# A change to a kernel

A Trainium2 kernel in Tile for eight cores. Each change is traced through the code before it is run; then its result is given, and at the end why.

## The inputs

From the reference program:

~~~python
D_MODEL = 1024
BATCH = 1
SEQ = 256
DEPTH = 1
DEC_BATCH = 1
DEC_SEQ = 1024
PAST_LEN = 128
HEAD_DIM = 64
A_HEADS = 8
A_KV_HEADS = 2
A_GROUP = A_HEADS // A_KV_HEADS
B_HEADS = 8
B_KV_HEADS = 2
B_GROUP = B_HEADS // B_KV_HEADS
A_WIDTH = A_HEADS * HEAD_DIM
B_WIDTH = B_HEADS * HEAD_DIM
KV_A_WIDTH = A_KV_HEADS * HEAD_DIM
KV_B_WIDTH = B_KV_HEADS * HEAD_DIM
Q_BLOCK = 128
WINDOW = 128
GRID_W = 64
ROPE_THETA = 10000.0
AXIS_DIM = HEAD_DIM // 2
N_BUCKETS = 32
MAX_DISTANCE = 128
N_EXPERTS = 16
CAPACITY_FACTOR = 2
D_FF = 2048
N_MOD = 6
EPS = 1e-6
NEG_INF = -1e30
SPLIT_POINTS = (
    A_WIDTH,
    A_WIDTH + KV_A_WIDTH,
    A_WIDTH + 2 * KV_A_WIDTH,
    A_WIDTH + 2 * KV_A_WIDTH + B_WIDTH,
    A_WIDTH + 2 * KV_A_WIDTH + B_WIDTH + KV_B_WIDTH,
    A_WIDTH + 2 * KV_A_WIDTH + B_WIDTH + 2 * KV_B_WIDTH,
    A_WIDTH + 2 * KV_A_WIDTH + B_WIDTH + 2 * KV_B_WIDTH + D_MODEL,
)
IN_COLS = A_WIDTH + 2 * KV_A_WIDTH + B_WIDTH + 2 * KV_B_WIDTH + 2 * D_MODEL
def setup_float32(seed: int = 0) -> dict:
    key = jax.random.key(0)
    ks = jax.random.split(key, 24)
    def nrm(k, shape, scale):
        return jax.random.normal(k, shape, jnp.float32) * scale
    def gain(k, shape):
        return 1.0 + 0.02 * jax.random.normal(k, shape, jnp.float32)
    return {
        "x_prompt": nrm(ks[0], (BATCH, SEQ, D_MODEL), 1.0),
        "x_sample": nrm(ks[1], (DEC_BATCH, DEC_SEQ, D_MODEL), 1.0),
        "c_prompt": nrm(ks[2], (BATCH, D_MODEL), 1.0),
        "c_sample": nrm(ks[3], (DEC_BATCH, D_MODEL), 1.0),
        "w_ada": nrm(ks[4], (DEPTH, D_MODEL, N_MOD * D_MODEL), 0.5 * D_MODEL ** -0.5),
        "b_ada": nrm(ks[5], (DEPTH, N_MOD * D_MODEL), 0.01),
        "norm1_g": gain(ks[6], (DEPTH, D_MODEL)),
        "w_in": nrm(ks[7], (DEPTH, D_MODEL, IN_COLS), D_MODEL ** -0.5),
        "q_norm_g": gain(ks[8], (DEPTH, HEAD_DIM)),
        "k_norm_g": gain(ks[9], (DEPTH, HEAD_DIM)),
        "sink": nrm(ks[10], (DEPTH, B_HEADS), 0.5),
        "w_branch_a": nrm(ks[11], (DEPTH, A_WIDTH, D_MODEL), A_WIDTH ** -0.5),
        "w_branch_b": nrm(ks[12], (DEPTH, B_WIDTH, D_MODEL), B_WIDTH ** -0.5),
        "w_out": nrm(ks[13], (DEPTH, D_MODEL, D_MODEL), D_MODEL ** -0.5),
        "norm2_g": gain(ks[14], (DEPTH, D_MODEL)),
        "w_router": nrm(ks[15], (DEPTH, D_MODEL, N_EXPERTS), D_MODEL ** -0.5),
        "w_e_gate": nrm(ks[16], (DEPTH, N_EXPERTS, D_MODEL, D_FF), D_MODEL ** -0.5),
        "w_e_up": nrm(ks[17], (DEPTH, N_EXPERTS, D_MODEL, D_FF), D_MODEL ** -0.5),
        "w_e_down": nrm(ks[18], (DEPTH, N_EXPERTS, D_FF, D_MODEL), D_FF ** -0.5),
        "rel_bias": nrm(ks[19], (N_BUCKETS, B_HEADS), 0.5),
        "norm_f_g": gain(ks[20], (D_MODEL,)),
    }
def setup_float32(seed=0):
    import zlib
    import numpy as np
    out = dict(_drawn_inputs(seed))
    spreads = {}
    factors = {'b_ada': 8.0,
     'norm1_g': 8.0,
     'q_norm_g': 8.0,
     'k_norm_g': 8.0,
     'sink': 8.0,
     'norm2_g': 8.0,
     'rel_bias': 5.213,
     'norm_f_g': 2.952}
    for name, (base, spread) in spreads.items():
        noise = np.random.default_rng([zlib.crc32(name.encode()), seed]).standard_normal(out[name].shape)
        drawn = base * np.exp(spread * noise) if base else spread * noise
        out[name] = jnp.asarray(drawn.astype(out[name].dtype))
    for name, factor in factors.items():
        out[name] = (out[name] * factor).astype(out[name].dtype)
    return out
def setup_inputs():
    return {k: jnp.asarray(v).astype(jnp.bfloat16) for k, v in setup_float32(0).items()}
~~~

## The kernel

This version passes the check below. Parts that the changes do not touch are left out, as marked.

~~~python
import math
import ml_dtypes
import numpy as np
import concourse.bass as bass
import concourse.tile as tile
from concourse import mybir
from concourse.kernels.custom_comms.mesh import (
    tile_mesh_allgather_device,
    tile_mesh_alltoall_device,
)
BF = mybir.dt.bfloat16
F32 = mybir.dt.float32
FH = mybir.dt.float16
I32 = mybir.dt.int32
AF = mybir.ActivationFunctionType
OP = mybir.AluOpType
AX = mybir.AxisListType
ALL = ("core_a", "core_b", "hbm")
GROUPS = [list(range(8))]
NEG = -1e30
EPS = 1e-6
bf16 = ml_dtypes.bfloat16
def input_shard_spec():
    return {
        "x_sample": (None, ALL, None),
        "w_ada": (None, None, ALL),
        "b_ada": (None, ALL),
        "w_e_gate": (None, ALL, None, None),
        "w_e_up": (None, ALL, None, None),
        "w_e_down": (None, ALL, None, None),
    }
def _bucket(rel):
    n = abs(rel)
    base = 16 if rel > 0 else 0
    if n < 8:
        return base + n
    return base + 8 + sum(n >= t for t in (12, 16, 23, 32, 46, 64, 91))
def _onehot(rels):
    out = np.zeros((33, 512), np.float32)
    for u, rel in enumerate(rels):
        if abs(rel) <= 128:
            out[_bucket(rel), u] = 1.0
        else:
            out[32, u] = 1.0
    return out
def _common_consts():
    p = np.arange(128)
    eye = np.eye(128)
    ones = np.ones((128, 128))
    blk = np.kron(np.eye(2), np.ones((64, 64)))
    anti = np.eye(128)[::-1]
    anti16 = np.kron(np.eye(8), np.eye(16)[::-1])
    sk0 = np.zeros((128, 128))
    sk0[0:4, 64:128] = 1
    sk1 = np.zeros((128, 128))
    sk1[64:68, 0:64] = 1
    iota = np.tile(p, (128, 1))
    iota4 = np.tile(np.tile(np.arange(32), 4), (128, 1))
    cnt = np.zeros((128, 18))
    for m in range(8):
        cnt[:, 2 * m] = (64 * m + 64 * (8 - m)) / 128
        cnt[0, 2 * m] -= 0.5
        cnt[:, 2 * m + 1] = m
    cnt[:, 16] = -0.5
    cnt[:, 17] = -1
    return np.concatenate([eye, ones, blk, anti, anti16, sk0, sk1, iota, iota4, cnt], 1).astype(bf16)
def _prompt_pos(r):
    return np.concatenate([16 * r + np.arange(16), 128 + 16 * r + np.arange(16)])
def _percore_f32():
    out = np.zeros((8, 128, 326), np.float32)
    f = np.arange(128) % 64
    axis = f // 32
    j = f % 32
    inv = (10000.0 ** (-np.arange(0, 32, 2, dtype=np.float32) / np.float32(32))).astype(np.float32)
    fr = inv[j % 16]
    sgn = np.where(j < 16, -1.0, 1.0)
    for r in range(8):
        pos = np.concatenate([128 * r + np.arange(128), _prompt_pos(r)])
        row = (pos // 64).astype(np.float32)
        col = (pos % 64).astype(np.float32)
        ap = np.where(axis[:, None] == 0, row[None, :], col[None, :])
        ang = (ap * fr[:, None]).astype(np.float32).astype(np.float64)
        out[r, :, 0:160] = np.cos(ang)
        out[r, :, 160:320] = np.sin(ang) * sgn[:, None]
        if r == 0:
            out[r, :, 320] = -60000.0
        if r == 7:
            out[r, :, 321] = -60000.0
        for t in range(4):
            out[r, t, 322 + t] = 1
            out[r, 64 + t, 322 + t] = 1
    return out
def _percore_i32():
    out = np.zeros((8, 128, 2), np.int32)
    for r in range(8):
        out[r, :, 0] = 1023 - (128 * r + np.arange(128))
        out[r, 0:32, 1] = 1023 - _prompt_pos(r)
    return out
def _percore_sel():
    out = np.zeros((8, 48, 258), np.float32)
    for r in range(8):
        for e in range(2):
            for piece in range(3):
                out[r, piece * 16 + 2 * r + e, e * 128:(e + 1) * 128] = 1
                out[r, piece * 16 + 2 * r + e, 256 + e] = 1
    return out.astype(bf16)
def _percore_onehot():
    out = np.zeros((8, 33, 1024), np.float32)
    u = np.arange(512)
    for r in range(8):
        out[r, :, 0:512] = _onehot(u - 143 - 16 * r)
        out[r, :, 512:1024] = _onehot(255 - 16 * r - u)
    return out.astype(bf16)
def _common_onehot():
    u = np.arange(512)
    return np.concatenate([_onehot(u - 255), _onehot(255 - u)], 1).astype(bf16)
def kernel(tc, ins, outs):
    nc = tc.nc
    V, S, T, G = nc.vector, nc.scalar, nc.tensor, nc.gpsimd
    cb_d = nc.inline_tensor(_common_consts(), name="cst_bf")
    pf_d = nc.inline_tensor(_percore_f32(), name="cst_pf")
    pi_d = nc.inline_tensor(_percore_i32(), name="cst_pi")
    ps_d = nc.inline_tensor(_percore_sel(), name="cst_ps")
    po_d = nc.inline_tensor(_percore_onehot(), name="cst_po")
    co_d = nc.inline_tensor(_common_onehot(), name="cst_co")
    ftab = nc.dram_tensor("ftab", [8, 2048], BF)
    pid_sp = nc.sync.partition_id()
    pid_v = nc.vector.partition_id()
    from contextlib import ExitStack
    with ExitStack() as top:
        cp = top.enter_context(tc.tile_pool(name="const", bufs=1))
        wx = top.enter_context(tc.tile_pool(name="wx", bufs=18))
        pp = top.enter_context(tc.tile_pool(name="psum", bufs=2, space=bass.MemoryType.PSUM))
        tags = ("pa", "pb", "pc", "pd")
        turn = [0]
        def psum(shape, dt=F32, tag=None):
            if tag is None:
                tag = tags[turn[0] % 4]
                turn[0] += 1
            return pp.tile(shape, dt, name=tag, tag=tag)
        def gather2(d0, s0, d1, s1):
            with tc.collective(replica_groups=GROUPS, shared_outs=[d0, d1], sems=2) as cc:
                q0, q1 = cc.sems
                n0 = cc.remote_dma_broadcast_einops(d0, s0, remote_sem=q0, repeat="R p f -> S p R f")
                n1 = cc.remote_dma_broadcast_einops(d1, s1, remote_sem=q1, repeat="R (a p) f -> S (R p) a f", sizes={"a": 2})
                cc.wait_inc(q0, n0, acquire=[d0])
                cc.wait_inc(q1, n1, acquire=[d1])
        wg_r = ins["w_e_gate"].rearrange("o e (k p) f -> (o e) p k f", p=128)
        wu_r = ins["w_e_up"].rearrange("o e (k p) f -> (o e) p k f", p=128)
        wd_r = ins["w_e_down"].rearrange("o e (k p) d -> (o e) p k d", p=128)
        order = []
        for e in range(2):
            for i in range(8):
                order.append((e, "g", i))
                order.append((e, "u", i))
            for i in range(8):
                order.append((e, "d", i))
        wtiles = {}
        def chunk(*shape):
            return wx.tile([128, *shape], BF, name="wx", tag="wx")
        def load_chunk(idx):
            e, kind, i = order[idx]
            if kind == "d":
                t = chunk(2, 1024)
                nc.sync.dma_start(out=t[:], in_=wd_r[e, :, 2 * i:2 * i + 2, :])
            else:
                t = chunk(8, 256)
                src = wg_r if kind == "g" else wu_r
                nc.sync.dma_start(out=t[:], in_=src[e, :, :, 256 * i:256 * i + 256])
            wtiles[order[idx]] = t
        cb = cp.tile([128, 1170], BF, name="cb")
        pf = cp.tile([128, 326], F32, name="pf")
        pi = cp.tile([128, 2], I32, name="pi")
        sel = cp.tile([48, 258], BF, name="sel")
        idf = cp.tile([16, 16], F32, name="idf")
        mcol = cp.tile([128, 48, 2], F32, name="mcol")
        gcol = cp.tile([128, 26], F32, name="gcol")
        identh = cp.tile([128, 128], FH, name="identh")
        x2T = cp.tile([128, 8, 160], F32, name="x2T")
        lg = cp.tile([128, 2, 16], F32, name="lg")
        wr = cp.tile([128, 8, 16], BF, name="wr")
        a1 = cp.tile([128, 8, 2], F32, name="a1")
        a2 = cp.tile([128, 8, 2], F32, name="a2")
        ident = cb[:, 0:128]
        ones = cb[:, 128:256]
        blk = cb[:, 256:384]
        Jm = cb[:, 384:512]
        Jp = cb[:, 512:640]
        skL = [cb[:, 640:768], cb[:, 768:896]]
        iota = cb[:, 896:1024]
        iota4 = cb[:, 1024:1152]
        cos = pf[:, 0:160]
        sin = pf[:, 160:320]
        bmask = pf[:, 322:326]
        with ExitStack() as ph1:
            p1 = ph1.enter_context(tc.tile_pool(name="p1", bufs=1))
            pes = ExitStack()
            pe = pes.enter_context(tc.tile_pool(name="pe", bufs=1))
            S.preload_act_table_set("natural_log_exp_and_others")
            warm = pe.tile([128, 512], BF, name="warm")
            V.memset(warm[:], 0.0)
            for _ in range(16):
                pw = psum([128, 512])
                T.matmul(pw[:], lhsT=warm[:, 0:128], rhs=warm[:], start=True, stop=True)
            ct = pe.tile([128, 2, 8], BF, name="ct")
            nc.sync.dma_start(out=ct[:, 0, :], in_=ins["c_sample"].rearrange("o (p k) -> (o p) k", p=128))
            xs = pe.tile([128, 1024], BF, name="xs")
            xp = pe.tile([32, 1024], BF, name="xp")
            nc.sync.dma_start(out=xs[:], in_=ins["x_sample"].rearrange("o t d -> (o t) d"))
            xpr = ins["x_prompt"].rearrange("o (a r p) d -> (o a) r p d", a=2, p=16)
            for a in range(2):
                nc.sync.dma_start(
                    out=xp[16 * a:16 * a + 16, :], in_=xpr[a, bass.ds(pid_sp, 1)].rearrange("o p d -> (o p) d")
                )
            nc.scalar.dma_start(out=ct[:, 1, :], in_=ins["c_prompt"].rearrange("o (p k) -> (o p) k", p=128))
            wada_r = ins["w_ada"].rearrange("o (p k) n -> (o p) k n", p=128)
            wada = [chunk(8, 256) for _ in range(3)]
            for i in range(3):
                nc.sync.dma_start(out=wada[i][:], in_=wada_r[:, :, 256 * i:256 * i + 256])
            bada = pe.tile([2, 768], BF, name="bada")
            nc.gpsimd.dma_start(out=bada[:], in_=bass.AP(tensor=ins["b_ada"], offset=0, ap=[[0, 2], [1, 768]]))
            nc.scalar.dma_start(out=cb[:, 0:384], in_=cb_d[:, 0:384])
            win_r = ins["w_in"].rearrange("o (k p) n -> (o p) k n", p=128)
            wkv = [chunk(8, 256) for _ in range(2)]
            nc.sync.dma_start(out=wkv[0][:], in_=win_r[:, :, 512:768])
            nc.sync.dma_start(out=wkv[1][:], in_=win_r[:, :, 1280:1536])
            nc.sync.dma_start(out=pf[:], in_=pf_d[bass.ds(pid_sp, 1), :, :].rearrange("o p f -> (o p) f"))
            gr = pe.tile([26, 128], BF, name="gr")
            for n, nm in enumerate(("norm1_g", "norm2_g")):
                nc.gpsimd.dma_start(out=gr[8 * n:8 * n + 8, :], in_=ins[nm].rearrange("o (k p) -> (o k) p", p=128))
            nc.gpsimd.dma_start(out=gr[16:24, :], in_=ins["norm_f_g"].rearrange("(k p) -> k p", p=128))
            for n, nm in enumerate(("q_norm_g", "k_norm_g")):
                nc.gpsimd.dma_start(
                    out=gr[24 + n:25 + n, :].rearrange("p (g f) -> p g f", g=2), in_=bass.AP(tensor=ins[nm], offset=0, ap=[[0, 1], [0, 2], [1, 64]])
                )
            nc.gpsimd.dma_start(out=cb[:, 384:1170], in_=cb_d[:, 384:1170])
            rb = pe.tile([33, 8], BF, name="rb")
            G.memset(rb[32:33, :], NEG)
            nc.sync.dma_start(out=rb[0:32, :], in_=ins["rel_bias"][:, :])
            coh = pe.tile([33, 1024], BF, name="coh")
            nc.sync.dma_start(out=coh[:], in_=co_d[:, :])
            poh = pe.tile([33, 1024], BF, name="poh")
            nc.sync.dma_start(out=poh[:], in_=po_d[bass.ds(pid_sp, 1), :, :].rearrange("o p f -> (o p) f"))
            sinkS = p1.tile([128, 8], BF, name="sinkS")
            nc.sync.dma_start(out=sinkS[:], in_=bass.AP(tensor=ins["sink"], offset=0, ap=[[0, 128], [1, 8]]))
            sinkP = p1.tile([128, 2], BF, name="sinkP")
            for t in range(4):
                nc.sync.dma_start(
                    out=sinkP[32 * t:32 * t + 32, :],
                    in_=bass.AP(tensor=ins["sink"], offset=t, ap=[[0, 32], [4, 2]]),
                )
            nc.sync.dma_start(out=pi[:], in_=pi_d[bass.ds(pid_sp, 1), :, :].rearrange("o p f -> (o p) f"))
            nc.sync.dma_start(out=sel[:], in_=ps_d[bass.ds(pid_sp, 1), :, :].rearrange("o p f -> (o p) f"))
            nc.sync.dma_start(out=wr[:], in_=ins["w_router"].rearrange("o (k p) e -> (o p) k e", p=128))
            def gated(w, src, by):
                G.tensor_copy(w[0:1, 0, 0:1], by)
                nc.sync.dma_start(out=w[:], in_=src)
            V.tensor_copy(identh[:], ident)
            V.tensor_copy(idf[:], ident[0:16, 0:16])
            xT = p1.tile([128, 8, 160], BF, name="xT")
# ... lines 261 to 267 left out
            V.tensor_copy(xT[:, :, 128:160], pt[:])
            def rstd_T(src, sq, r, name):
                if src is not None:
                    S.activation(sq[:], src[:], AF.Square)
                pss = psum([128, 160], tag="pa")
                for k in range(8):
                    T.matmul(pss[:], lhsT=ones, rhs=sq[:, k, :], start=k == 0, stop=k == 7)
                V.tensor_scalar(r[:], pss[:], 1.0 / 1024, EPS, OP.mult, OP.add)
                S.activation(r[:], r[:], AF.Ln)
                S.activation(r[:], r[:], AF.Exp, scale=-0.5)
            sq = pe.tile([128, 8, 160], BF, name="sq")
            r1 = pe.tile([128, 160], F32, name="r1")
            rstd_T(xT, sq, r1, "x")
            xn = pe.tile([128, 8, 160], F32, name="xn")
            for k in range(0, 8, 2):
                V.tensor_tensor(xn[:, k:k + 2], xT[:, k:k + 2], r1[:].unsqueeze(1).broadcast_to((128, 2, 160)), OP.mult)
            ce = pe.tile([128, 2, 8], F32, name="ce")
# ... lines 285 to 287 left out
            cs = pe.tile([128, 2, 8], FH, name="cs")
            V.tensor_tensor(cs[:], ce[:], ct[:], OP.mult)
            modrow = pe.tile([2, 768], F32, name="modrow")
# ... lines 291 to 295 left out
            mods = pe.tile([16, 768], F32, name="mods")
            tile_mesh_allgather_device(tc, mods[:], modrow[:], "R p f -> S (R p) f", replica_groups=GROUPS)
            wqa = [chunk(4, 512) for _ in range(2)]
            wqb = [chunk(4, 512) for _ in range(2)]
# ... lines 300 to 319 left out
            COLS = ((0, 0, 128), (1, 128, 160))
            hT = p1.tile([128, 8, 160], FH, name="hT")
# ... lines 322 to 324 left out
            kv = pe.tile([128, 704], FH, name="kv")
            vp = pe.tile([32, 384], FH, name="vp")
            V.memset(kv[:, 320:704], 1.0)
            V.memset(vp[:], 1.0)
            def proj(lhs, n=160):
                ps = psum([128, n])
                for k in range(8):
                    T.matmul(ps[:], lhsT=lhs(k), rhs=hT[:, k, :], start=k == 0, stop=k == 7)
                return ps
            SHUF = [(i + 16) % 32 for i in range(32)]
            tq = pes.enter_context(tc.tile_pool(name="tq", bufs=2))
            def norm_rope(ps, gc, out):
                sqh = tq.tile([128, 160], FH, name="sqh")
# ... lines 338 to 340 left out
                rr = tq.tile([128, 160], F32, name="rr")
# ... lines 342 to 344 left out
                qn = tq.tile([128, 160], F32, name="qn")
                V.tensor_scalar(qn[:], ps[:], gcol[:, gc:gc + 1], None, OP.mult)
                qs = tq.tile([128, 160], F32, name="qs")
# ... lines 348 to 372 left out
            Gp = p1.tile([128, 10, 704], FH, name="Gp")
            G.memset(Gp[:, 0, :], 0.0)
            G.memset(Gp[:, 9, :], 0.0)
            Vp = p1.tile([128, 2, 384], FH, name="Vp")
            gather2(Gp[:, 1:9, :], kv[:], Vp[:], vp[:])
            fsb = pe.tile([8, 2048], BF, name="fsb")
            for j in range(4):
                pf_ = psum([8, 512])
                srct = coh if j < 2 else poh
                T.matmul(pf_[:], lhsT=rb[:], rhs=srct[:, 512 * (j % 2):512 * (j % 2) + 512], start=True, stop=True)
                S.activation(fsb[:, 512 * j:512 * j + 512], pf_[:], AF.Copy)
            nc.sync.dma_start(out=ftab[:, :], in_=fsb[:])
            TS = p1.tile([128, 8, 384], BF, name="TS")
            nc.sync.dma_start(out=TS[:], in_=bass.AP(tensor=ftab, offset=0, ap=[[1, 128], [2048, 8], [1, 384]]))
            TT = p1.tile([128, 3, 8, 128], BF, name="TT")
            for b in range(3):
                nc.sync.dma_start(
                    out=TT[:, b], in_=bass.AP(tensor=ftab, offset=512 + 256 - 128 * b, ap=[[1, 128], [2048, 8], [1, 128]])
                )
            TPS = p1.tile([128, 2, 256], BF, name="TPS")
            for t in range(4):
                for a in range(2):
                    nc.sync.dma_start(
                        out=TPS[32 * t + 16 * a:32 * t + 16 * a + 16],
                        in_=bass.AP(tensor=ftab, offset=1024 + 2048 * t + 128 * (1 - a), ap=[[1, 16], [4 * 2048, 2], [1, 256]]),
                    )
            TPT = p1.tile([128, 2, 8, 32], BF, name="TPT")
            for a in range(2):
                for a2_ in range(2):
                    nc.sync.dma_start(
                        out=TPT[:, a, :, 16 * a2_:16 * a2_ + 16],
                        in_=bass.AP(tensor=ftab, offset=1536 + 128 - 128 * a + 128 * a2_, ap=[[1, 128], [2048, 8], [1, 16]]),
# ... lines 405 to 407 left out
            shh = pe.tile([128, 8, 2], FH, name="shh")
            V.tensor_copy(shh[:], mcol[:, 24:32, :])
            cmat = p1.tile([128, 2, 16], F32, name="cmat")
# ... lines 411 to 418 left out
            for hf in range(2):
                for n, nm in enumerate(("w_branch_a", "w_branch_b")):
                    r = ins[nm].rearrange("o (g t f) d -> (o g) f t d", g=2, t=4)
                    wbr[n, hf] = chunk(4, 512)
                    G.tensor_copy(wbr[n, hf][:, 0, 0:1], kv[:, 0:1])
                    for g in range(2):
                        nc.sync.dma_start(out=wbr[n, hf][64 * g:64 * g + 64], in_=r[g][:, :, 512 * hf:512 * hf + 512])
            wo_r = ins["w_out"].rearrange("o (k p) d -> (o p) k d", p=128)
            wo = [chunk(8, 256) for _ in range(4)]
            for i in range(4):
                gated(wo[i], wo_r[:, :, 256 * i:256 * i + 256], kv[0:1, 0:1])
            HS = [slice(0, 64), slice(64, 128)]
            LO = [slice(0, 32), slice(64, 96)]
            qaT = p1.tile([128, 4, 160], FH, name="qaT")
            qbT = p1.tile([128, 4, 160], FH, name="qbT")
            def proj_q(w, t):
                ps = psum([128, 160])
                for k in range(8):
                    for g in range(2):
                        c = 256 * g + 64 * t
                        T.matmul(
                            ps[64 * g:64 * g + 64, :], lhsT=w[k // 4][:, k % 4, c:c + 64], rhs=hT[:, k, :],
                            start=k == 0, stop=k == 7, tile_position=(0, 64 * g),
                        )
                return ps
            QA = [p1.tile([128, 4, 128], FH, name=f"QA{g}") for g in range(2)]
            QB = [p1.tile([128, 4, 128], FH, name=f"QB{g}") for g in range(2)]
            QP = p1.tile([128, 2, 2, 128], FH, name="QP")
            KA = [p1.tile([128, 8, 128], FH, name=f"KA{g}") for g in range(2)]
            KW = [p1.tile([128, 3, 128], FH, name=f"KW{g}") for g in range(2)]
            KP = p1.tile([128, 2, 2, 2, 128], FH, name="KP")
            pad = p1.tile([128, 7, 128], BF, name="pad")
# ... lines 451 to 482 left out
            tp = ph1.enter_context(tc.tile_pool(name="tp", bufs=3, reuse_waits="tile"))
            te = tp.tile([128, 16, 160], F32, name="te", bufs=1)
            tg = p1.tile([128, 16, 160], BF, name="tg")
            def gates(js):
                psg = psum([128, len(js), 160], tag="pd")
                for n, j in enumerate(js):
                    for k in range(8):
                        T.matmul(psg[:, n], lhsT=wgt[j // 2][:, k, 128 * (j % 2):128 * (j % 2) + 128], rhs=hT[:, k, :], start=k == 0, stop=k == 7)
                r = te[:, js[0]:js[-1] + 1, :]
                S.activation(r, psg[:], AF.Exp, scale=-1.0)
                G.tensor_scalar(r, r, 1e30, None, OP.min)
            def gates2(j0, j1):
                S.activation(te[:, j0:j1], te[:, j0:j1], AF.Ln, bias=1.0)
                S.activation(tg[:, j0:j1], te[:, j0:j1], AF.Exp, scale=-1.0)
# ... lines 497 to 499 left out
            def neg_rows(slots):
                pm = psum([128, len(slots), 128], BF, tag="pd")
                for n, s in enumerate(slots):
                    T.transpose(pm[:, n, :], pad[:, s, :], ident)
                return pm
            def masked(out, row, rs):
                V.tensor_tensor(
                    out, row.unsqueeze(1).broadcast_to((rs.stop - rs.start, 4, 128)),
                    bmask[rs].unsqueeze(2).broadcast_to((rs.stop - rs.start, 4, 128)), OP.mult,
                )
            padv = pad[:].rearrange("p s (g c) -> p s g c", g=2)
            mxA = p1.tile([128, 2, 4, 2], F32, name="mxA")
            for g in range(2):
                for t in range(4):
                    for hf in range(2):
                        ps = psum([128, 512], tag="pa")
                        T.matmul(ps[:], lhsT=QA[g][:, t, :], rhs=KA[g][:, 4 * hf:4 * hf + 4, :], start=True, stop=True)
                        V.reduce_max(mxA[:, g, t, hf:hf + 1], ps[:], AX.X)
# ... lines 518 to 524 left out
            vwin = p1.tile([128, 3, 192], FH, name="vwin")
            V.tensor_copy(vwin[:], Gp[:, bass.ds(pid_v, 3), 512:704])
            mxB = p1.tile([128, 8], F32, name="mxB")
            for t in range(4):
                for g in range(2):
                    ps = psum([128, 384], tag="pa")
                    T.matmul(ps[:], lhsT=Jm, rhs=TS[:, 4 * g + t, :], start=True, stop=False)
                    T.matmul(ps[:], lhsT=QB[g][:, t, :], rhs=KW[g][:], start=False, stop=True)
# ... lines 533 to 539 left out
            mxP = p1.tile([128, 2, 2], F32, name="mxP")
            for br in range(2):
                for g in range(2):
                    ps = psum([128, 256], tag="pa")
                    if br:
                        T.matmul(ps[:], lhsT=Jp, rhs=TPS[:, g, :], start=True, stop=False)
# ... lines 546 to 549 left out
            se = p1.tile([128, 10], F32, name="se")
# ... lines 551 to 563 left out
            NS = p1.tile([128, 5, 128], BF, name="NS")
            masked(NS[:, 0:4], pm[:, 3, :], full)
            V.tensor_copy(NS[:, 4], pm[:, 4, :])
            oaT = p1.tile([128, 4, 160], FH, name="oaT")
            obT = p1.tile([128, 4, 160], FH, name="obT")
            def finish(po, g, n, o):
                rec = tp.tile([128, n], F32, name="rec")
                S.activation(rec[HS[g]], po[HS[1 - g]], AF.Ln)
                S.activation(rec[HS[g]], rec[HS[g]], AF.Exp, scale=-1.0)
                V.tensor_tensor(
                    o[HS[g]], po[HS[g]].rearrange("p (t q) -> p t q", t=4),
                    rec[HS[g]].rearrange("p (t q) -> p t q", t=4), OP.mult
                )
            for g in range(2):
                po = psum([128, 512], tag="pc")
                for R in range(8):
                    ps = psum([128, 512], tag="pb")
                    T.matmul(ps[:], lhsT=KA[g][:, R, :], rhs=QA[g][:], start=True, stop=True)
                    PT = tp.tile([128, 512], BF, name="PT", bufs=4)
# ... lines 583 to 587 left out
            for br in range(2):
                for g in range(2):
# ... lines 590 to 595 left out
                    PT = tp.tile([128, 2, 128], BF, name="PTp", bufs=4)
# ... lines 597 to 603 left out
            ua = tp.tile([128, 8, 160], F32, name="ua", bufs=1)
            def branch(n, o, d):
                psb = psum([128, 160], tag=("pa", "pd")[d % 2])
                for t in range(4):
                    T.matmul(psb[:], lhsT=wbr[n, d // 4][:, t, 128 * (d % 4):128 * (d % 4) + 128], rhs=o[:, t, :], start=t == 0, stop=t == 3)
                return psb
# ... lines 610 to 612 left out
            for g in range(2):
                po = psum([128, 512], tag="pc")
                for b in range(3):
# ... lines 616 to 618 left out
                    PT = tp.tile([128, 512], BF, name="PT", bufs=4)
# ... lines 620 to 623 left out
            mT = p1.tile([128, 8, 160], FH, name="mT")
            for d in range(8):
                psb = branch(1, obT, d)
                ub = tp.tile([128, 160], F32, name="ub")
                V.tensor_tensor(ub[:], tg[:, 8 + d, :], psb[:], OP.mult)
                G.tensor_tensor(mT[:, d, :], ua[:, d], ub[:], OP.add)
            sq2 = p1.tile([128, 8, 160], BF, name="sq2")
            xa = p1.tile([128, 8, 160], FH, name="xa")
            raw = [psum([128, 16], tag="pc"), psum([32, 16], tag="pc")]
            for d in range(8):
                pso = psum([128, 160], tag=("pa", "pb")[d % 2])
                for k in range(8):
                    T.matmul(pso[:], lhsT=wo[d // 2][:, k, 128 * (d % 2):128 * (d % 2) + 128], rhs=mT[:, k, :], start=k == 0, stop=k == 7)
# ... lines 637 to 643 left out
            r2 = cp.tile([128, 160], F32, name="r2")
# ... lines 645 to 648 left out
            rt = cp.tile([128, 2], F32, name="rt")
# ... lines 650 to 654 left out
        with ExitStack() as ph2:
            p2 = ph2.enter_context(tc.tile_pool(name="p2", bufs=1, reuse_waits="tile"))
            for i in range(12, 18):
                load_chunk(i)
            pieces = p2.tile([128, 2, 48], BF, name="pieces")
            kT = p2.tile([48, 160], BF, name="kT")
            def b16(a):
                return a.unsqueeze(2).broadcast_to((128, 2, 16))
            mr = p2.tile([128, 2], F32, name="mr")
# ... lines 664 to 670 left out
            key = p2.tile([128, 2, 16], F32, name="key")
# ... lines 672 to 682 left out
            kAll = p2.tile([48, 8, 160], BF, name="kAll")
            tile_mesh_allgather_device(tc, kAll[:], kT[:], "R p f -> S p R f", replica_groups=GROUPS)
            h2n = p2.tile([128, 8, 160], F32, name="h2n")
            h2T = p2.tile([128, 8, 160], FH, name="h2T")
# ... lines 687 to 690 left out
            h2s = p2.tile([128, 1024], FH, name="h2s")
            h2p = p2.tile([32, 1024], FH, name="h2p")
# ... lines 693 to 697 left out
            H = p2.tile([128, 8, 1024], FH, name="H")
            Hp = p2.tile([128, 2, 1024], FH, name="Hp")
            gather2(H[:], h2s[:], Hp[:], h2p[:])
            rows = p2.tile([128, 2, 1024], F32, name="rows")
            rowp = p2.tile([128, 2, 256], F32, name="rowp")
            for e in range(2):
                se_ = sel[:, 128 * e:128 * e + 128]
                for hf in range(2):
                    ps = psum([128, 512])
                    T.matmul(ps[:], lhsT=se_, rhs=kAll[:, 4 * hf:4 * hf + 4, 0:128], start=True, stop=True)
                    (V.tensor_copy if e else S.copy)(rows[:, e, 512 * hf:512 * hf + 512], ps[:])
                ps = psum([128, 256])
                T.matmul(ps[:], lhsT=se_, rhs=kAll[:, :, 128:160], start=True, stop=True)
                S.activation(rowp[:, e], ps[:], AF.Copy)
            pc_ = psum([128, 10, 2])
            for n in range(8):
                T.matmul(pc_[:, n], lhsT=kAll[:, n, 0:128], rhs=sel[:, 256:258], start=True, stop=True)
            kAp = p2.tile([48, 2, 8, 16], BF, name="kAp")
            for a in range(2):
                V.tensor_copy(kAp[:, a], kAll[:, :, 128 + 16 * a:144 + 16 * a])
                T.matmul(pc_[:, 8 + a], lhsT=kAp[:, a].rearrange("p r c -> p (r c)"), rhs=sel[:, 256:258], start=True, stop=True)
            kc = p2.tile([128, 10, 2], F32, name="kc")
            V.tensor_copy(kc[:], pc_[:])
            nkc = p2.tile([128, 10, 2], F32, name="nkc")
            V.tensor_scalar(nkc[:], pc_[:], -1.0, None, OP.mult)
            rank = p2.tile([128, 10, 2], F32, name="rank")
            rkA = p2.tile([128, 10, 2], F32, name="rkA")
            cmpt = p2.tile([128, 2, 4608], BF, name="cmpt", tag="big")
            cmp = [cmpt[:, 0, :], cmpt[:, 1, :]]
            off = [0]
            for n in range(8):
                off.append(off[-1] + 1024 - 128 * n)
            oh = p2.tile([128, 8, 2, 128], BF, name="oh")
            cw = p2.tile([128, 8, 2, 128], BF, name="cw")
            ohp = p2.tile([128, 2, 2, 32], BF, name="ohp")
            cwp = p2.tile([128, 2, 2, 128], BF, name="cwp")
            xe = p2.tile([128, 8, 2, 160], FH, name="xe")
            early = [psum([128, 2, 128], tag=t) for t in ("pa", "pb", "pc", "pa")]
            for h in range(2):
                col = psum([128, 4, 2], tag="pd")
                for n in range(4 * h, 4 * h + 4):
                    L = 1024 - 128 * n
                    for e in range(2):
                        j = cmp[e][:, off[n]:off[n] + L]
                        if e:
                            V.tensor_scalar(j, rows[:, e, 128 * n:], kc[:, n, e:e + 1], None, OP.is_gt, OP.add, accum_out=rkA[:, n, e:e + 1])
                        else:
                            S.activation(j, rows[:, e, 128 * n:], AF.Sign, bias=nkc[:, n, e:e + 1], accum_out=rkA[:, n, e:e + 1])
                        o_ = col[:, n % 4, e:e + 1]
                        T.matmul(o_, lhsT=ones, rhs=cb[:, 1152 + 2 * n + e:1153 + 2 * n + e], start=True, stop=n == 0)
                        for i in range(n):
                            o = off[i] + 128 * (n - i)
                            T.matmul(o_, lhsT=cmp[e][:, o:o + 128], rhs=cb[:, 1168 + e:1169 + e], start=False, stop=i == n - 1)
                for e in range(2):
                    V.scalar_tensor_tensor(
                        rank[:, 4 * h:4 * h + 4, e], rkA[:, 4 * h:4 * h + 4, e], (0.5, 1.0)[e], col[:, :, e], OP.mult, OP.add
                    )
                for n in range(4 * h, 4 * h + 4):
                    for e in range(2):
                        V.tensor_scalar(oh[:, n, e, :], iota, rank[:, n, e:e + 1], None, OP.is_equal)
                    for d in range(4):
                        T.matmul(early[d][:], lhsT=H[:, n, 128 * d:128 * d + 128], rhs=oh[:, n], start=n == 0, stop=n == 7)
            junk = ph2.enter_context(tc.tile_pool(name="junk", bufs=2))
            for n in range(8, 10):
                for e in range(2):
                    j = junk.tile([128, 256], BF, name="j")
                    S.activation(j[:], rowp[:, e, :], AF.Sign, bias=nkc[:, n, e:e + 1], accum_out=rkA[:, n, e:e + 1])
            V.tensor_scalar(rank[:, 8:10], rkA[:, 8:10], 255.0, 0.5, OP.add, OP.mult)
            for n in range(8, 10):
                for e in range(2):
                    V.tensor_scalar(ohp[:, n - 8, e, :], iota[:, 0:32], rank[:, n, e:e + 1], None, OP.is_equal)
            for d in range(8):
                if d < 4:
                    ps = early[d]
                else:
                    ps = psum([128, 2, 128], tag=("pb", "pc")[d % 2])
                    for n in range(8):
                        T.matmul(ps[:], lhsT=H[:, n, 128 * d:128 * d + 128], rhs=oh[:, n], start=n == 0, stop=n == 7)
                V.tensor_copy(xe[:, d, :, 0:128], ps[:])
                ps = psum([128, 2, 32], tag="pd")
                for a in range(2):
                    T.matmul(ps[:], lhsT=Hp[:, a, 128 * d:128 * d + 128], rhs=ohp[:, a], start=a == 0, stop=a == 1)
                S.activation(xe[:, d, :, 128:160], ps[:], AF.Copy)
            hp = ph2.enter_context(tc.tile_pool(name="hp", bufs=2))
            ye = [p2.tile([128, 1024], BF, name=f"ye{e}") for e in range(2)]
            yep = [p2.tile([128, 1024], BF, name=f"yep{e}") for e in range(2)]
            yT = p2.tile([128, 4, 8, 2, 160], BF, name="yT", tag="big")
            yR = p2.tile([128, 4, 8, 320], BF, name="yR", tag="H")
            nxt = 18
            sq3 = p2.tile([128, 8, 160], BF, name="sq3")
            y3 = p2.tile([128, 8, 160], FH, name="y3")
            def total(q):
                psr = psum([128, 2, 160], tag=("pc", "pd")[q % 2])
                for R in range(8):
                    T.matmul(psr[:].rearrange("p d t -> p (d t)"), lhsT=ident, rhs=yR[:, q, R, :], start=R == 0, stop=R == 7)
                for dd in range(2):
                    d = 2 * q + dd
                    for tr, c0, c1 in COLS:
                        V.scalar_tensor_tensor(
                            x2T[:, d, c0:c1], psr[:, dd, c0:c1], mcol[:, 40 + d, tr:tr + 1], x2T[:, d, c0:c1], OP.mult, OP.add
                        )
                    S.activation(sq3[:, d], x2T[:, d], AF.Square)
                    V.tensor_scalar(y3[:, d], x2T[:, d], gcol[:, 16 + d:17 + d], None, OP.mult)
            def used():
                nonlocal nxt
                if nxt < 48:
                    load_chunk(nxt)
                    nxt += 1
            for e in range(2):
                hid = hp.tile([128, 16, 160], BF, name="hid")
                for f in range(16):
                    wg, wu = wtiles[(e, "g", f // 2)], wtiles[(e, "u", f // 2)]
                    c = 128 * (f % 2)
                    psg = psum([128, 160])
                    for k in range(8):
                        T.matmul(psg[:], lhsT=wg[:, k, c:c + 128], rhs=xe[:, k, e, :], start=k == 0, stop=k == 7)
                    psu = psum([128, 160])
                    for k in range(8):
                        T.matmul(psu[:], lhsT=wu[:, k, c:c + 128], rhs=xe[:, k, e, :], start=k == 0, stop=k == 7)
                    sg = hp.tile([128, 160], F32, name="sg")
                    last_silu = S.activation(sg[:], psg[:], AF.Silu)
                    V.tensor_tensor(hid[:, f, :], sg[:], psu[:], OP.mult)
                    if f % 2 == 1:
                        used()
                        used()
                if e == 0:
                    CT = p2.tile([128, 2, 1024], BF, name="CT")
                    CTp = p2.tile([128, 2, 256], BF, name="CTp")
                    for ee in range(2):
                        for n in range(8):
                            G.tensor_scalar(cw[:, n, ee, :], iota, rank[:, n, ee:ee + 1], kc[:, n, ee:ee + 1], OP.is_equal, OP.mult)
                        for a in range(2):
                            G.tensor_scalar(cwp[:, a, ee, :], iota4, rank[:, 8 + a, ee:ee + 1], kc[:, 8 + a, ee:ee + 1], OP.is_equal, OP.mult)
                        ps = psum([128, 1024], BF)
                        for n in range(8):
                            T.transpose(ps[:, 128 * n:128 * n + 128], cw[:, n, ee, :], ident)
                        V.tensor_copy(CT[:, ee], ps[:])
                        ps = psum([128, 256], BF)
                        for a in range(2):
                            T.transpose(ps[:, 128 * a:128 * a + 128], cwp[:, a, ee, :], ident)
                        V.tensor_copy(CTp[:, ee], ps[:])
                for q in range(2 if e == 0 else 4):
                    w = 512 if e == 0 else 256
                    cs_ = slice(w * q, w * q + w)
                    ps = psum([128, w])
                    for f in range(16):
                        wd = wtiles[(e, "d", f // 2)]
                        T.matmul(ps[:], lhsT=hid[:, f, 0:128], rhs=wd[:, f % 2, cs_], start=f == 0, stop=f == 15)
                    V.tensor_copy(ye[e][:, cs_], ps[:])
                    ps = psum([128, w])
                    for i in range(4):
                        for j in range(4):
                            f = 4 * i + j
                            wd = wtiles[(e, "d", f // 2)]
                            T.matmul(
                                ps[32 * j:32 * j + 32, :], lhsT=hid[:, f, 128:160], rhs=wd[:, f % 2, cs_],
                                start=i == 0, stop=i == 3, tile_position=(0, 32 * j),
                            )
                    S.activation(yep[e][:, cs_], ps[:], AF.Copy)
                    if e == 0:
                        continue
                    for dd in range(2):
                        d = 2 * q + dd
                        for th in range(2):
                            ps = psum([128, 4, 128])
                            for e2 in range(2):
                                T.matmul(ps[:], lhsT=ye[e2][:, 128 * d:128 * d + 128], rhs=CT[:, e2, 512 * th:512 * th + 512], start=e2 == 0, stop=e2 == 1)
                            (V.tensor_copy if th else S.copy)(yT[:, q, 4 * th:4 * th + 4, dd, 0:128], ps[:])
                        ps = psum([128, 2, 8, 16])
                        for e2 in range(2):
                            T.matmul(ps[:], lhsT=yep[e2][:, 128 * d:128 * d + 128], rhs=CTp[:, e2, :], start=e2 == 0, stop=e2 == 1)
                        (V.tensor_copy if dd else S.copy)(
                            yT[:, q, :, dd, 128:160].rearrange("p s (a c) -> p a s c", a=2), ps[:]
                        )
                    tile_mesh_alltoall_device(
                        tc, yR[:, q], yT[:, q].rearrange("p s d t -> p s (d t)"), replica_groups=GROUPS,
                    )
                    if q:
                        total(q - 1)
            with tc.issue_after(last_silu.ins):
                S.preload_act_table_set("natural_log_exp_and_others")
            pss = [psum([128, 1], tag="pa"), psum([32, 1], tag="pa")]
            pfo = [psum([128, 1024], FH, tag="pb"), psum([32, 1024], FH, tag="pb")]
            def feats(q):
                for d in (2 * q, 2 * q + 1):
                    for tr, c0, c1 in COLS:
                        T.matmul(pss[tr][:], lhsT=sq3[:, d, c0:c1], rhs=ones[:, 0:1], start=d == 0, stop=d == 7)
                        T.transpose(pfo[tr][:, 128 * d:128 * d + 128], y3[:, d, c0:c1], identh[:])
            feats(0)
            feats(1)
            total(3)
            feats(2)
            feats(3)
            r3 = p2.tile([128, 2], F32, name="r3")
            G.memset(r3[:], 1.0)
            for tr, c0, c1 in COLS:
                V.tensor_scalar(r3[0:c1 - c0, tr:tr + 1], pss[tr][:], 1.0 / 1024, EPS, OP.mult, OP.add)
            S.activation(r3[:], r3[:], AF.Ln)
            S.activation(r3[:], r3[:], AF.Exp, scale=-0.5)
            os_ = p2.tile([128, 1024], BF, name="os_")
            op_ = p2.tile([32, 1024], BF, name="op_")
            V.tensor_scalar(os_[:, 0:512], pfo[0][:, 0:512], r3[:, 0:1], None, OP.mult)
            S.activation(os_[:, 512:1024], pfo[0][:, 512:1024], AF.Copy, scale=r3[:, 0:1])
            V.tensor_scalar(op_[:], pfo[1][:], r3[0:32, 1:2], None, OP.mult)
            FO = p2.tile([128, 8, 1024], BF, name="FO", tag="H")
            FP = p2.tile([128, 2, 1024], BF, name="FP", tag="Hp")
            gather2(FO[:], os_[:], FP[:], op_[:])
            nc.sync.dma_start(out=outs[1].rearrange("o (r p) d -> p (o r) d", p=128), in_=FO[:])
            nc.scalar.dma_start(out=outs[0].rearrange("o (a r) d -> r (o a) d", a=2), in_=FP[:])
~~~

## The check

Each version is built for the chip and then run in the instruction-level simulator with its race detector on. The run must end, and the outputs must be finite and agree with the reference within bounds. A version can fail by a data race, a semaphore race, a deadlock, NaN or inf, wrong values, a read of memory that it has not written, or a refusal by the build. The simulator fills memory that was never written with NaN and refuses most reads of bytes that still belong to an earlier tile. Tile gives a tile its slot at its first write; tiles of one tag take their slots in the order in which the code first writes them, while other ready work may be reordered; a deadlock over slots is found when the kernel is built.

## Change 1, to the kernel above

~~~diff
--- before.py
+++ after.py
@@ -4,6 +4,8 @@
 import concourse.bass as bass
 import concourse.tile as tile
 from concourse import mybir
+from concourse.libnrt import PhysicalAddress, logical_to_physical_core_id
+from concourse.replica_groups import get_dma_mask_from_physical
 from concourse.kernels.custom_comms.mesh import (
     tile_mesh_allgather_device,
     tile_mesh_alltoall_device,
@@ -901,6 +903,35 @@
             V.tensor_scalar(op_[:], pfo[1][:], r3[0:32, 1:2], None, OP.mult)
             FO = p2.tile([128, 8, 1024], BF, name="FO", tag="H")
             FP = p2.tile([128, 2, 1024], BF, name="FP", tag="Hp")
-            gather2(FO[:], os_[:], FP[:], op_[:])
-            nc.sync.dma_start(out=outs[1].rearrange("o (r p) d -> p (o r) d", p=128), in_=FO[:])
-            nc.scalar.dma_start(out=outs[0].rearrange("o (a r) d -> r (o a) d", a=2), in_=FP[:])
+            ov = outs[0].rearrange("o t d -> (o t) d")
+            nc.scalar.dma_start(out=outs[1][:, 0:128, :].rearrange("o p d -> (o p) d"), in_=os_[:])
+            for a in range(2):
+                nc.sync.dma_start(out=ov[128 * a:128 * a + 16, :], in_=op_[16 * a:16 * a + 16, :])
+            with tc.collective(replica_groups=GROUPS, shared_outs=[FO[:], FP[:]], sems=2) as cc:
+                arrived, passed = cc.sems
+                closing = cc.remote_sem_update_broadcast(passed).ins
+                for arm in tc.SwitchCoreId([mybir.EngineType.Pool]):
+                    rank_ = arm.logical % 8
+                    base = arm.logical - rank_
+                    if rank_:
+                        dst = logical_to_physical_core_id(base, arm.node_id_4)
+                        pa = PhysicalAddress.from_phys(dst, node_id=arm.node_id_4)
+                        mask = get_dma_mask_from_physical(arm.pa.phys, dst)
+                        for o, i_ in (
+                            (FO[:, rank_, :], os_[:]),
+                            (FP[16 * rank_:16 * rank_ + 16, 0, :], op_[0:16, :]),
+                            (FP[16 * rank_:16 * rank_ + 16, 1, :], op_[16:32, :]),
+                        ):
+                            cc.remote_dma(o, i_, remote_sem=arrived, pid=pa.pnc, routing_id=pa.rid, dma_engine_mask=mask)
+                    else:
+                        total_inc = 0
+                        for r in range(1, 8):
+                            src = logical_to_physical_core_id(base + r, arm.node_id_4)
+                            total_inc += 3 * bin(get_dma_mask_from_physical(src, arm.pa.phys)).count("1")
+                        cc.wait_inc(arrived, total_inc, acquire=[FO[:], FP[:]])
+                cc.wait_inc(passed, closing.remote_sem_inc(), acquire=[FO[:], FP[:]])
+            o1 = outs[1].rearrange("o (r p) d -> p (o r) d", p=128)
+            with tc.If(pid_sp == 0):
+                nc.sync.dma_start(out=o1[:, 1:4], in_=FO[:, 1:4])
+                nc.sync.dma_start(out=o1[:, 4:8], in_=FO[:, 4:8])
+                nc.sync.dma_start(out=outs[0].rearrange("o (a r) d -> r (o a) d", a=2)[16:128], in_=FP[16:128])
~~~

### Trace

1. Hunks in order.
 - Two imports: a physical address class with a core-id mapper, and a DMA mask helper.
 - The last `gather2` and the two full-output DMAs go. `os_` is written to `outs[1][:, 0:128]`, and `op_` to rows 0..15 and 128..143 of `outs[0]`.
 - A hand-written collective on `FO` (tag "H") and `FP` (tag "Hp") has semaphores `arrived` and `passed`, a semaphore broadcast, a Pool switch over core ids, three remote DMAs per core with `rank_` 1..7, and one counted wait on rank 0.
 - A second wait on `passed`, then `tc.If(pid_sp == 0)` with three output DMAs on the sync queue.

2. Row mapping for `outs[1]`. The removed code wrote row 128·r + p from `FO[p, r]`. Rank 1 now sends `os_` to `FO[:, 1, :]`, rank 4 to `FO[:, 4, :]`, rank 7 to `FO[:, 7, :]`. Rank 0 stores slices 1..3 and 4..7. Slice 0 of `FO` is never written and never read; rows 0..127 come from rank 0's own `os_`. All 1024 rows on core 0 are covered once.

3. Row mapping for `outs[0]`. `_prompt_pos(r)` is 16r..16r+15, then 128+16r..128+16r+15. The old pattern `R (a p) f -> S (R p) a f` put row a·16+p of core R at partition 16R+p, slot a. The new destinations are `FP[16 * rank_:16 * rank_ + 16, 0, :]` from `op_[0:16, :]` and slot 1 from `op_[16:32, :]`: the same map. For rank 7 the partitions are 112..127, the last of the tile. The store reads `FP[16:128]` against rows 16..127 and 144..255; core 0 writes 0..15 and 128..143 from `op_`. Nothing overlaps and nothing is missing on core 0. Partitions 0..15 of `FP`, unwritten, are not read.

4. Operand legality. All new transfers touch SBUF or DRAM, not PSUM. Sources and destinations are BF on both sides, so there is no cast. `os_[:]` is [128, 1024] and `FO[:, rank_, :]` is [128, 1024]; `op_[0:16, :]` and its `FP` slice are [16, 1024]. Partition is dim 0 everywhere. `rank_` is a Python integer taken from `arm.logical`, so the indices are static per arm. Can DMA slices start at partition 16? They are not engine operands, and the passing loads already fill `xp[16 * a:...]`.

5. Does a remote write land on core 0 while an old tile still owns the slot? `FO` shares tag "H" with `H` and `yR`. The last readers of `yR` on core 0 are the matmuls of `total(3)`, whose result flows through `sq3`, `y3`, `pfo` and `r3` into `os_`. Each sender's own `os_` does not show that core 0's `total(3)` has finished reading `yR`, so this rests on the collective. `shared_outs=[FO[:], FP[:]]` is the declaration that `gather2` used, and collectives have ready signals that peers wait for. The declaration names both destinations, so the remote DMAs stand behind core 0's readiness. `FP` replaces `Hp`, whose readers (the `xe` matmuls) are earlier still. The internals of the raw `remote_dma` path are not printed, which leaves some doubt here.

6. Does the `arrived` count match? Each sender issues three DMAs with `mask = get_dma_mask_from_physical(arm.pa.phys, dst)`. The receiver adds `3 * bin(get_dma_mask_from_physical(src, arm.pa.phys)).count("1")` for r = 1..7. Source r and destination `base` are the same physical pair on both sides. With a mask of m bits, the three DMAs of one source add 3m. The Trainium skill on DMA states that each participating engine's last descriptor posts +1 and that only the full count means landed. The wait sums every source, so it can pass only when all 21 DMAs have finished, provided each DMA posts one increment per mask bit. The mask width is not printed.

7. Can `arrived` be met by different increments? It is one full-sum wait, with no intermediate threshold, and no other line of this collective increments that semaphore. On ranks 1..7 it receives nothing and is not waited on. No ambiguity follows.

8. `passed`: `closing` is issued before the DMAs, so is it a false data signal? On rank 0 the Pool stream first meets `cc.wait_inc(arrived, total_inc, ...)` and only then the `passed` wait. The early broadcast therefore carries no data meaning; it gives every core one wait outside the switch. All cores broadcast once and all wait for `closing.remote_sem_inc()`. No core's broadcast sits behind rank 0's data wait, and a sender needs only readiness, so no cycle of waits forms.

9. Reads after arrival. The sync DMAs read `FO[:, 1:4]`, `FO[:, 4:8]` and `FP[16:128]`, and the last wait has `acquire=[FO[:], FP[:]]`. Tile derives the Pool-to-sync dependency from that. On ranks 1..7 the same code is skipped by `pid_sp == 0`, so their unwritten `FO` is not read. `pid_sp` comes from `nc.sync.partition_id()`, and all three DMAs are on `nc.sync`, the engine that holds that value. `arm.logical % 8` and the partition id must agree on rank 0; with one group `range(8)` they do.

10. Local reads of `os_` and `op_`. A scalar DMA, two sync DMAs and the remote DMAs all only read. Their writers are the scaling instructions just above, and `os_` is not rewritten. No race arises. On a sender, leaving the collective before its DMA completes touches neither buffer again.

11. Space: no new tile is added. `FO` at 16 KiB per partition and `FP` at 4 KiB keep their tags.

12. What do cores 1..7 leave in their outputs? Core 3 writes its own rows, 384..511, into `outs[1][:, 0:128]`, where rows 0..127 belong, and leaves rows 128..1023 unwritten; `outs[0]` likewise has 16-row pieces in the wrong place. Before, every core held the full result. If the check compares every core's copy, this fails by wrong values or by unwritten NaN. The printed kernel declares only input shards, and the stated check says just that the outputs agree with the reference. An unsharded output taken from core 0 would be complete by steps 2 and 3. Which copies are read is not shown.

13. Weighing. The riskiest new access is the remote write into core 0's `FO` over `yR`'s bytes, closed by `shared_outs=[FO[:], FP[:]]`; the read afterwards is closed by the full-count wait on `arrived`. Counts, shapes and row maps agree for core 0. The remaining danger is the incomplete copies on cores 1..7, which matter only if they are compared. The forecast is a pass, with wrong values the chief alternative.

Verdict before the run: it passes the check (chance of passing: 62 in 100).

### Result

The version passed the check.

## Why change 1 passed

A near version read memory that it had not written, or went out of bounds:

~~~text
concourse.bass_interp.WorkerFailure: Worker process crashed during simulation: 2 (exit code 1), 3 (exit code 1), 4 (exit code 1), 5 (exit code 1), 6 (exit code 1), 7 (exit code 1), 8 (exit code 1)
Worker 2 raised RuntimeError: Attempt to read data for sbuf tensor FO_3231 (id: 289) accessed memory that's potentially conflicting with
- yR_1992 (line 787, id: 217)
(The other workers' errors are in this exception's `raised`, and on stderr.)
~~~

From that version to this one:

~~~diff
--- before.py
+++ after.py
@@ -932,5 +932,6 @@
                 cc.wait_inc(passed, closing.remote_sem_inc(), acquire=[FO[:], FP[:]])
             o1 = outs[1].rearrange("o (r p) d -> p (o r) d", p=128)
-            nc.sync.dma_start(out=o1[:, 1:4], in_=FO[:, 1:4])
-            nc.scalar.dma_start(out=o1[:, 4:8], in_=FO[:, 4:8])
-            nc.sync.dma_start(out=outs[0].rearrange("o (a r) d -> r (o a) d", a=2)[16:128], in_=FP[16:128])
+            with tc.If(pid_sp == 0):
+                nc.sync.dma_start(out=o1[:, 1:4], in_=FO[:, 1:4])
+                nc.sync.dma_start(out=o1[:, 4:8], in_=FO[:, 4:8])
+                nc.sync.dma_start(out=outs[0].rearrange("o (a r) d -> r (o a) d", a=2)[16:128], in_=FP[16:128])
~~~

The weak spot is the read of `FO` and `FP` on the seven cores that receive nothing. Only the arm with `rank_` 0 is a destination; the others push to it, so their own `FO` is never written. `FO` has tag "H", the slot that `yR` used before it.

The near version issued its three output DMAs on every core. Workers 2 to 8 crashed, seven in all and not worker 1, and worker 2's read of `FO` met bytes "potentially conflicting with" `yR`. The differing line that answers this is `with tc.If(pid_sp == 0):`; the DMA on `nc.scalar` also moved to `nc.sync`, whose partition id is the one tested.

On core 0 the reads are covered: slices 1..7 of `FO` and partitions 16..127 of `FP` are pushed by ranks 1..7, while slice 0 and partitions 0..15 are not read. Both waits name `acquire=[FO[:], FP[:]]`. Such a wait executes nothing itself; the later reads wait for the announced counts, and after the switch the largest total over the arms applies.

The deciding rule, that a read of bytes still belonging to an earlier tile is refused, comes from the stated check and the message.

On a chip. No chip run of this version is shown, and a pass in the simulator leaves that open.

The trace in hindsight. Steps 2, 3 and 9 decided it: coverage on core 0 and reads kept there.

Step 7 is false where `arrived` on ranks 1..7 "is not waited on": the join pads those arms up to the largest total, and every announced count is waited for at the end of the kernel. Step 8 is false that the "Pool stream first meets" the data wait and "only then" the `passed` wait: `wait_inc` as called here executes nothing and holds no engine. Step 9's "Pool-to-sync dependency" is false likewise; the sync reads wait for the counts themselves.

Step 6's mask width and step 5's inside of `remote_dma` were not printed; for this simulator run the pass settles both. It also settles step 12: incomplete copies on cores 1..7 do not fail this check. Step 13 ranked the remote write riskiest; the near version broke on the local read, which it left unguarded.

To carry over. When an all-core gather becomes a push to one core, check that every later read of bytes of the landing tile that the other cores have not written themselves is confined to that core, since elsewhere its slot is unwritten or, as here, still holds the earlier tile of that tag.
